# A change to a kernel

A Trainium2 kernel in raw Bass. Each change is traced through the code before it is run; then its result is given, and at the end why.

## The inputs

From the reference program:

~~~python
D_MODEL = 1024
BATCH = 1
SEQ = 1024
DEPTH = 1
DEC_BATCH = 8
DEC_SEQ = 4
PAST_LEN = 4096
PAGE_SIZE = 128
N_META = 16
MIX_WIDTH = D_MODEL
GLA_HEADS = 4
GLA_DV = MIX_WIDTH // 2 // GLA_HEADS
GLA_DK = GLA_DV // 2
GLA_GATE_RANK = 16
GLA_TAU = 16.0
GLA_CHUNK = 64
MLA_HEADS = 8
MLA_DV = MIX_WIDTH // 2 // MLA_HEADS
MLA_NOPE = 64
MLA_ROPE = 32
MLA_Q_LORA = 384
MLA_KV_LORA = 256
MLA_SCALE = (MLA_NOPE + MLA_ROPE) ** -0.5
ROPE_BASE = 10000.0
Q_BLOCK = 128
D_FF = 2816
CONV_W = 3
DN_ALPHA = (2.0 * DEPTH) ** 0.25
DN_BETA = (8.0 * DEPTH) ** -0.25
NORM_EPS = 1e-5
NEG_INF = -1e30
IN_SIZES = (GLA_HEADS * GLA_DK, GLA_HEADS * GLA_DK, GLA_HEADS * GLA_DV, GLA_HEADS * GLA_DV,
            GLA_GATE_RANK, MLA_Q_LORA, MLA_KV_LORA, MLA_ROPE)
IN_OFFSETS = tuple(int(o) for o in np.cumsum(IN_SIZES)[:-1])
IN_COLS = int(sum(IN_SIZES))
V_START = 2 * GLA_HEADS * GLA_DK
V_END = V_START + GLA_HEADS * GLA_DV
kernel_name = 'hymba_gla_mla_deepnorm_step'
~~~

The reference program's inputs, by name, type and shape:

~~~text
x_prompt: float32 [1, 1024, 1024]
x_sample: float32 [8, 4, 1024]
cache_ckv: float32 [320, 128, 256]
cache_krope: float32 [320, 128, 32]
page_table: int32 [8, 32]
state_gla: float32 [8, 4, 64, 128]
state_conv: float32 [8, 2, 2816]
meta_tokens: float32 [16, 1024]
ln_emb_g: float32 [1024]
ln_emb_b: float32 [1024]
w_in: float32 [1024, 2224]
w_gate_up: float32 [16, 256]
b_gate: float32 [256]
gla_norm_g: float32 [128]
mla_q_norm_g: float32 [384]
mla_kv_norm_g: float32 [256]
w_uq: float32 [384, 768]
w_uk: float32 [256, 512]
w_uv: float32 [256, 512]
w_o: float32 [1024, 1024]
ln1_g: float32 [1024]
ln1_b: float32 [1024]
w_ffn_in: float32 [1024, 5632]
conv_w: float32 [3, 2816]
conv_b: float32 [2816]
w_down: float32 [2816, 1024]
ln2_g: float32 [1024]
ln2_b: float32 [1024]
~~~

## The kernel

This version passes the check below. Parts that the changes do not touch are left out, as marked.

~~~python
from contextlib import ExitStack
import numpy as np
import concourse.bass as bass
from concourse import mybir
ALU = mybir.AluOpType
ACT = mybir.ActivationFunctionType
AX = mybir.AxisListType
F32 = mybir.dt.float32
F32R = mybir.dt.float32r
I32 = mybir.dt.int32
P = 128
D = 1024
KC = D // P
# ... lines 14 to 19 left out
NT = 1 + SEQ // P
# ... lines 21 to 32 left out
ALPHA = 2.0 ** 0.25
# ... lines 34 to 47 left out
def shape_constants():
# ... lines 49 to 54 left out
    for i in range(NT):
        r = slice(col0(i), col0(i) + rows(i))
# ... lines 57 to 73 left out
    s = np.ones((P, T), np.float32)
# ... lines 75 to 80 left out
def build(nc, ins, outs):
    with ExitStack() as ctx:
        base = 16512
        limit = 229344 - base
        def at(name, shape, off, dt=F32):
            n = int(np.prod(shape[1:])) * 4
            assert off + n <= limit, (name, off, n, limit)
            return nc.alloc_sbuf_tensor_at(name, list(shape), dt, offset=base + off)
        def sem(name):
            return ctx.enter_context(nc.semaphore(name))
        ps = ctx.enter_context(nc.psum_tensor("ps", [P, 8, 512], F32))
# ... lines 92 to 97 left out
        lng = at("lng", [P, D], 5440)
        lnb = at("lnb", [P, D], 9536)
# ... lines 100 to 104 left out
        O_V, O_GATE, O_ZT = E0 + 135680, E0 + 154112, E0 + 172544
        hT_hi = at("hT_hi", [P, KC, T], E0, F32R)
        hT_lo = at("hT_lo", [P, KC, T], E0 + 34304, F32R)
        W_AT = (O_RING, O_RING + 16384, O_V + 2048)
        w_raw = [at(f"w_raw{i}", [P, KC, 256], o) for i, o in enumerate(W_AT)]
        w_lo = [at(f"w_lo{i}", [P, KC, 256], o, F32R) for i, o in enumerate(W_AT)]
        w_hi = [at(f"w_hi{i}", [P, KC, 256], o + 8192, F32R) for i, o in enumerate(W_AT)]
        qg = at("qg", [P, 2, T], O_QG)
        kg = at("kg", [P, 2, T], O_QG + 8576)
        v_t = at("v_t", [P, NT, 512], O_V)
        gate_t = at("gate_t", [P, NT, 512], O_GATE)
        zt = at("zt", [P, NT, ZT], O_ZT)
        qlat = at("qlat", [P, 2, DEC_B, MH, DEC_T], 5440)
        qrs = at("qrs", [P, 2, MH, DEC_T], 7488)
        krs = at("krs", [P, NS], 8512)
        mrow = at("mrow", [P, NT, 4], 8640)
        rsum = at("rsum", [P, 4, 2], 8800)
        mx = at("mx", [P, 2, 4], 8928)
        krt = at("krt", [P, 4, NT, 16], 9536)
        qrot = [at(f"qrot{i}", [P, MH, ROPE], 9536 + 1024 * i) for i in range(2)]
        rtmp = at("rtmp", [P, 4, MH, 16], 11584)
        mhalf18 = at("mhalf18", [P, NT, 2], 9056)
        junk = at("junk", [P, QL], 11840)
        XS = 4
        xs = [at(f"xs{i}", [P, D], O_GATE + 4096 * i) for i in range(XS)]
        AB_TILES = list(range(1, NT)) + [0]
        const_loaded = sem("const_loaded")
        gain_loaded = sem("gain_loaded")
        ident_loaded = sem("ident_loaded")
        x_loaded = [sem(f"x_loaded{i}") for i in range(XS)]
        h_stored = [sem(f"h_stored{i}") for i in range(XS)]
        stats_done = sem("stats_done")
        ssq_done = sem("ssq_done")
        mla_rstd = sem("mla_rstd")
        rms_done = sem("rms_done")
        latent_stored = sem("latent_stored")
        v_zeroed = sem("v_zeroed")
        rstd_done = sem("rstd_done")
        h_ready = sem("h_ready")
        pool_step = sem("pool_step")
        dve_step = sem("dve_step")
        act_step = sem("act_step")
        turned = sem("turned")
        hi_done = sem("hi_done")
        lo_done = sem("lo_done")
        w_loaded = [sem(f"w_loaded{i}") for i in range(3)]
        w_hi_done = sem("w_hi_done")
        w_split = sem("w_split")
        group_done = sem("group_done")
        group_out = sem("group_out")
        h_res = nc.dram_tensor("h_res", (T, D), F32, kind="Internal").ap()
        steps = {"dve": 0, "pool": 0, "act": 0}
        def dve_settle(ins):
            steps["dve"] += 1
            ins.then_inc(dve_step, 1)
            nc.vector.wait_ge(dve_step, steps["dve"])
        def pool_settle(ins):
            steps["pool"] += 1
            ins.then_inc(pool_step, 1)
            nc.gpsimd.wait_ge(pool_step, steps["pool"])
        def act_settle(ins):
            steps["act"] += 1
            ins.then_inc(act_step, 1)
            nc.scalar.wait_ge(act_step, steps["act"])
        def mm3(out, a, b, start, stop):
            (ah, al), (bh, bl) = a, b
# ... lines 171 to 188 left out
        def load_x(sp, n):
# ... lines 190 to 193 left out
            if i == 0:
                sp.dma_start(xs[n % XS][0:NS, :], ins["x_sample"].rearrange("b t d -> (b t) d")).then_inc(x_loaded[n % XS], 16)
                sp.dma_start(xs[n % XS][NS:ROWS0, :], ins["meta_tokens"]).then_inc(x_loaded[n % XS], 16)
            else:
                sp.dma_start(xs[n % XS][:, :], ins["x_prompt"][0, P * (i - 1):P * i, :]).then_inc(x_loaded[n % XS], 16)
        def x_count(n):
            return 16 * (n // XS + 1) + (16 if AB_TILES[n] == 0 else 0)
        def load_w(sp, s):
            if s > S_TAIL:
                sp.wait_ge(group_done, last_group[W_SLOT.index(W_SLOT[s]) if W_TURN[s] == 1 else s - 2] + 1)
            _, c, n = SLABS[s]
            sp.dma_start(w_raw[W_SLOT[s]][:, :, 0:n],
                         ins["w_in"][:, c:c + n].rearrange("(k p) n -> p k n", p=P)).then_inc(w_loaded[W_SLOT[s]], 16)
        def w_hi_act(act, s):
            n, slot = SLABS[s][2], W_SLOT[s]
            act.wait_ge(w_loaded[slot], 16 * (W_TURN[s] + 1))
            nc.scalar.activation(w_hi[slot][:, :, 0:n], w_raw[slot][:, :, 0:n], ACT.Copy).then_inc(w_hi_done, 1)
        def w_lo_dve(dve, s):
            n, slot = SLABS[s][2], W_SLOT[s]
            dve.wait_ge(w_hi_done, s + 1)
            nc.vector.tensor_tensor(w_lo[slot][:, :, 0:n], w_raw[slot][:, :, 0:n],
                                    w_hi[slot][:, :, 0:n].bitcast(F32), ALU.subtract).then_inc(w_split, 1)
        def sp_ab(sp):
            load_x(sp, 0)
            for t, name in ((lng, "ln_emb_g"), (lnb, "ln_emb_b")):
                sp.dma_start(t[:, :], ins[name].rearrange("(a d) -> a d", a=1).broadcast_to((P, D))).then_inc(gain_loaded, 16)
            load_w(sp, 0)
            load_x(sp, 1)
            load_w(sp, 1)
            load_x(sp, 2)
            load_x(sp, 3)
            sp.dma_start(consts[:, P:C_N], ins["c_f32"][:, P:C_N]).then_inc(const_loaded, 16)
            sp.dma_start(gmask[:, :], ins["c_mask"]).then_inc(const_loaded, 16)
            sp.dma_start(kvg[:, :], ins["mla_kv_norm_g"].rearrange("(a d) -> a d", a=1).broadcast_to((P, KVL))).then_inc(const_loaded, 16)
            for name, src in (("q_norm", ins["mla_q_norm_g"]), ("b_gate", ins["b_gate"]), ("gla_norm", ins["gla_norm_g"]),
                              ("conv_w", ins["conv_w"].rearrange("j f -> (j f)")), ("conv_b", ins["conv_b"])):
                n = src.shape[0] // P
                sp.dma_start(vrow[V_ROWS[name]:V_ROWS[name] + n, :], src.rearrange("(r c) -> r c", c=P)).then_inc(const_loaded, 16)
            sp.dma_start(lane[:, :], ins["c_lane"]).then_inc(const_loaded, 16)
            sp.dma_start(ptab[:, :], ins["page_table"].rearrange("b (w q) -> (b w) q", q=16)).then_inc(const_loaded, 16)
            load_w(sp, 2)
            for i in range(4, NT):
# ... lines 236 to 241 left out
            sp.dma_start(wgu[:, :], ins["w_gate_up"]).then_inc(gla_loaded, 16)
            sp.dma_start(scanm[:, :], ins["c_scan"]).then_inc(gla_loaded, 16)
# ... lines 244 to 246 left out
        def norm_stats(j, n, x):
            st = stat[0:n, 16 * j:16 * j + 12].rearrange("p (a s) -> p a s", a=2)
            nc.vector.bn_stats(st[:, 0, :], x[:, 0:512])
            dve_settle(nc.vector.bn_stats(st[:, 1, :], x[:, 512:1024]))
            return nc.vector.bn_aggr(stat[0:n, 16 * j + 12:16 * j + 14], stat[0:n, 16 * j:16 * j + 12])
        def norm_rstd(j, n):
            r = stat[0:n, 16 * j + 14:16 * j + 15]
            pool_settle(nc.gpsimd.tensor_scalar(r, stat[0:n, 16 * j + 13:16 * j + 14], EPS, None, ALU.add))
            return nc.gpsimd.tensor_tensor(r, r, mhalf[0:n, 0:1], ALU.pow)
        def norm_apply(j, n, x, g=lng, b=lnb):
            dve_settle(nc.vector.scalar_tensor_tensor(out=x, in0=x, scalar=stat[0:n, 16 * j + 12:16 * j + 13],
                                                      in1=g[0:n, :], op0=ALU.subtract, op1=ALU.mult))
            return nc.vector.scalar_tensor_tensor(out=x, in0=x, scalar=stat[0:n, 16 * j + 14:16 * j + 15],
                                                  in1=b[0:n, :], op0=ALU.mult, op1=ALU.add)
        def dve_ab(dve):
            def low_half(j):
                i = AB_TILES[j]
                for h in range(2):
                    dve.wait_ge(hi_done, 2 * j + h + 1)
                    c, n = col0(i), rows(i)
                    nc.vector.tensor_tensor(hT_lo[:, 4 * h:4 * h + 4, c:c + n],
                                            ps[:, h, :].rearrange("p (k t) -> p k t", k=4)[:, :, 0:n],
                                            hT_hi[:, 4 * h:4 * h + 4, c:c + n].bitcast(F32),
                                            ALU.subtract).then_inc(lo_done, 1)
            for j in range(NT):
                n = rows(AB_TILES[j])
                if j == 1:
                    w_lo_dve(dve, 0)
                    low_half(0)
                dve.wait_ge(x_loaded[j % XS], x_count(j))
                norm_stats(j, n, xs[j % XS][0:n, :]).then_inc(stats_done, 1)
                if j >= 2:
                    low_half(j - 1)
                if j in (1, 6):
                    w_lo_dve(dve, {1: 1, 6: 2}[j])
                if j == 0:
                    dve.wait_ge(gain_loaded, 32)
                dve.wait_ge(rstd_done, j + 1)
                norm_apply(j, n, xs[j % XS][0:n, :]).then_inc(h_ready, 1)
            dve.wait_ge(const_loaded, N_CONST)
            nc.vector.tensor_scalar(pagef[:, :, :], ptab[:, :].unsqueeze(2).broadcast_to((2 * DEC_B, 16, 8)), 8.0, None,
                                    mult).then_inc(pages_ready, 1)
            low_half(NT - 1)
            dve.wait_ge(turned, 2 * NT + 1)
            dve_settle(nc.vector.tensor_scalar(first_row[:, :], ps[:, 1, P:P + 2 * DEC_B], lane[:, 0:1], None, add))
            nc.vector.tensor_copy(rope_at[:, :], first_row[:, :])
            for s in range(4):
                last = nc.vector.tensor_scalar(row_at[:, :, s], first_row[:, :], 4.0, float(s), mult, add)
            last.then_inc(pages_ready, 1)
            nc.vector.tensor_copy(vcol[:, :], ps[:, 1, 0:V_N]).then_inc(vcol_done, 1)
            w_lo_dve(dve, 3)
            w_lo_dve(dve, 4)
            dve.wait_ge(group_out, last_group[S_TAIL] + 1)
            dve.wait_ge(h_ready, NT)
# ... lines 301 to 303 left out
            for j, (x, y) in enumerate(((x1, cos), (x2, sin), (x2, cos), (x1, sin))):
                last = nc.vector.tensor_tensor(krt[:, j, :, :], x, y, ALU.mult)
            dve_settle(last)
            nc.vector.tensor_tensor(x1, krt[:, 0, :, :], krt[:, 1, :, :], ALU.subtract)
            nc.vector.tensor_tensor(x2, krt[:, 2, :, :], krt[:, 3, :, :], ALU.add)
            dve.wait_ge(mla_rstd, 1)
            for i in range(NT):
                x = zt[:, i, Z_Q:Z_Q + QL]
                nc.vector.tensor_scalar(x, x, mrow[:, i, 2:3], None, ALU.mult)
                x = zt[:, i, Z_C:Z_C + KVL]
                nc.vector.scalar_tensor_tensor(out=x, in0=x, scalar=mrow[:, i, 3:4], in1=kvg[:, :],
                                               op0=ALU.mult, op1=ALU.mult).then_inc(rms_done, 1)
# ... lines 316 to 322 left out
        def cumulate(dve, m):
            dve.wait_ge(log_done, m + 1)
            dve_settle(nc.vector.scalar_tensor_tensor(out=t_b[:, m, :], in0=t_x[:, m, :], scalar=0.0,
# ... lines 326 to 328 left out
            dve_settle(nc.vector.tensor_tensor_scan(t_x[:, m, :], scanm[:, :], t_b[:, m, :], 0.0, ALU.mult, ALU.add))
        def offsets(dve):
            for m in range(2):
                for run in RUNS:
                    a, b, n = run
                    x = by_run(t_x, m, run)
                    last = nc.vector.tensor_tensor(by_run(t_b, m, run), x[:, :, n - 1:n].broadcast_to((P, (b - a) // n, n)),
                                                   x, ALU.subtract)
            last.then_inc(offset_done, 1)
            for m in range(2):
                for run in RUNS:
                    a, b, n = run
                    x = by_run(t_x, m, run)
                    last = nc.vector.tensor_tensor(by_run(t_a, m, run), x,
                                                   x[:, :, n // 2:n // 2 + 1].broadcast_to((P, (b - a) // n, n)), ALU.subtract)
            last.then_inc(offset_done, 1)
        def products(dve):
            dve.wait_ge(group_out, last_group[S_K] + 1)
            dve.wait_ge(exp_done, 1)
            dve_settle(nc.vector.tensor_tensor(kd[:, :, :], kg[:, :, :], t_b[:, :, :], ALU.mult))
            dve.wait_ge(exp_done, 3)
            nc.vector.tensor_tensor(kg[:, :, :], kg[:, :, :], t_a[:, :, :], ALU.mult)
            dve.wait_ge(exp_done, 4)
            dve_settle(nc.vector.scalar_tensor_tensor(out=qb[:, :, :], in0=qg[:, :, :], scalar=GK ** -0.5, in1=t_x[:, :, :],
                                                      op0=ALU.mult, op1=ALU.mult))
            nc.vector.scalar_tensor_tensor(out=qg[:, :, :], in0=qg[:, :, :], scalar=GK ** -0.5, in1=t_e[:, :, :],
                                           op0=ALU.mult, op1=ALU.mult).then_inc(decayed, 1)
        def rstd(pool, j):
            pool.wait_ge(stats_done, j + 1)
            norm_rstd(j, rows(AB_TILES[j])).then_inc(rstd_done, 1)
        def pool_ab(pool):
            pool_settle(nc.gpsimd.memset(mhalf[:, :], -0.5))
            nc.gpsimd.memset(v_t[:, 0, :], 0.0).then_inc(v_zeroed, 1)
            nc.gpsimd.memset(zt[:, 0, :], 0.0).then_inc(v_zeroed, 1)
            for j, i in enumerate(AB_TILES):
                n = rows(i)
                x = xs[j % XS][0:n, :]
                if j == 0:
                    rstd(pool, 0)
                if j + 1 < NT:
                    rstd(pool, j + 1)
                pool.wait_ge(h_ready, j + 1)
                pool.dma_start(h_res[col0(i):col0(i) + n, :], x).then_inc(h_stored[j % XS], 16)
            pool_settle(nc.gpsimd.memset(mhalf18[:, :, :], -0.5))
            pool.wait_ge(ssq_done, 1)
            for j, n in enumerate((QL, KVL)):
                last = nc.gpsimd.tensor_scalar(mrow[:, :, 2 + j], mrow[:, :, j], 1.0 / n, EPS, ALU.mult, ALU.add)
            pool_settle(last)
# ... lines 377 to 383 left out
        def mm_group(pe, g):
            s, what = groups[g]
            kind, _, n = SLABS[s]
            if g >= MMB:
                pe.wait_ge(group_out, g - MMB + 1)
            pe.wait_ge(w_split, s + 1)
            bank = 2 + g % MMB
            w = (w_hi[W_SLOT[s]], w_lo[W_SLOT[s]])
            if kind in "qk":
                m, b = what
                c, n = NB[b]
                for k in range(KC):
                    last = mm3(ps[:, bank, 0:n], [x[:, k, P * m:P * m + P] for x in w],
                               [x[:, k, c:c + n] for x in (hT_hi, hT_lo)], k == 0, k == KC - 1)
            else:
                c = col0(what)
                for k in range(KC):
                    last = mm3(ps[:, bank, 0:n], [x[:, k, c:c + P] for x in (hT_hi, hT_lo)],
                               [x[:, k, 0:n] for x in w], k == 0, k == KC - 1)
            last.then_inc(group_done, 1)
        def pe_ab(pe):
            pe.wait_ge(ident_loaded, 16)
            g = 0
            for j, i in enumerate(AB_TILES):
                if j >= 1:
                    pe.wait_ge(lo_done, 2 * j)
                    mm_group(pe, g)
                pe.wait_ge(h_ready, j + 1)
                for h in range(2):
                    for k in range(4):
                        last = nc.tensor.transpose(ps[:, h, P * k:P * k + rows(i)],
                                                   xs[j % XS][0:rows(i), P * (4 * h + k):P * (4 * h + k) + P],
                                                   ident[0:rows(i), 0:rows(i)])
                    last.then_inc(turned, 1)
                if j >= 1:
                    mm_group(pe, g + 1)
                    g += 2
            pe.wait_ge(lo_done, 2 * NT)
            pe.wait_ge(const_loaded, N_CONST)
            pe.wait_ge(pages_ready, 1)
            nc.tensor.transpose(ps[:, 1, 0:V_N], vrow[:, :], ident[0:V_N, 0:V_N])
            n = 2 * DEC_B
# ... lines 426 to 448 left out
            c, n = NB[b]
            if j == 0:
                pe.wait_ge(gla_loaded, 32)
                pe.wait_ge(a_out, 3)
            if j >= 2:
                pe.wait_ge(gate_out, j - 1)
            nc.tensor.matmul(ps[:, j % 2, 0:n], wgu[:, P * m:P * m + P], aT[:, c:c + n], start=True, stop=True).then_inc(gate_mm, 1)
        def act_ab(act):
            act.dma_start(ident, ins["c_f32"][:, 0:P]).then_inc(ident_loaded, 16)
            def out_group(g):
                s, what = groups[g]
                kind, cw, n = SLABS[s]
                act.wait_ge(group_done, g + 1)
                if kind == "g" and cw == W_G and what == TILES[0]:
                    act.wait_ge(decayed, 1)
                if kind in "vt" and what == 0:
                    act.wait_ge(v_zeroed, 2)
                bank = 2 + g % MMB
                if kind in "qk":
                    m, b = what
                    c, n = NB[b]
                    dst = (qg if kind == "q" else kg)[:, m, c:c + n]
                    src = ps[:, bank, 0:n]
                else:
                    r = rows(what)
                    src = ps[0:r, bank, 0:n]
                    dst, c = {"v": (v_t, cw - W_V), "g": (gate_t, cw - W_G), "t": (zt, cw - W_TAIL)}[kind]
                    dst = dst[0:r, what, c:c + n]
                nc.scalar.activation(dst, src, ACT.Silu if kind == "g" else ACT.Copy).then_inc(group_out, 1)
            g = 0
            w_hi_act(act, 0)
            for j, i in enumerate(AB_TILES):
                for h in range(2):
                    act.wait_ge(turned, 2 * j + h + 1)
                    c, n = col0(i), rows(i)
                    nc.scalar.activation(hT_hi[:, 4 * h:4 * h + 4, c:c + n],
                                         ps[:, h, :].rearrange("p (k t) -> p k t", k=4)[:, :, 0:n],
                                         ACT.Copy).then_inc(hi_done, 1)
                if j == 0:
                    w_hi_act(act, 1)
                if j == 4:
                    w_hi_act(act, 2)
                if j >= 2:
                    out_group(g)
                    out_group(g + 1)
                    g += 2
# ... lines 495 to 560 left out
        t_a = at("t_a", [P, 2, T], O_GATE)
        t_e = at("t_e", [P, 2, T], O_GATE + 8576)
# ... lines 563 to 568 left out
        scanm = at("scanm", [P, T], O_GATE + 8576)
        aT = at("aT", [RANK, T], O_GATE + 12864)
# ... lines 571 to 574 left out
        catT = at("catT", [P, KC, T], E0 + 68640)
# ... lines 576 to 612 left out
        mult, add, sub = ALU.mult, ALU.add, ALU.subtract
# ... lines 614 to 618 left out
        def sp_c(sp):
            sp.wait_ge(group_done, last_group[7] + 1)
            for m in range(2):
                sp.dma_start(s_in[:, m, :, :], ins["state_gla"][:, 2 * m:2 * m + 2, :, :]
# ... lines 623 to 772 left out
        def dve_c(dve):
            dve.wait_ge(group_done, len(groups))
            dve_settle(nc.vector.memset(orow[:, :, :], 0.0))
# ... lines 776 to 795 left out
            def states(i):
                for c in range(2):
# ... lines 798 to 801 left out
                    for m in range(2):
                        last = nc.vector.scalar_tensor_tensor(
                            out=sst[(n + 1) % 4][:, m, :], in0=sst[n % 4][:, m, :], scalar=ebl[:, m, 9 + n:10 + n],
                            in1=ps[:, 2 + c, P * m:P * m + P], op0=mult, op1=add)
                    last.then_inc(state_ready, 1)
                    dve.wait_ge(state_ready, 2 + n + 1)
            def gated(i):
# ... lines 809 to 812 left out
                dve_settle(nc.vector.tensor_tensor(ogb[i % 2][0:r, :, :, :].rearrange("p m h e -> p (m h) e"),
                                                   osb[i % 2][0:r, :, :, :].rearrange("p m h e -> p (m h) e"),
                                                   gate_t[0:r, i, :].rearrange("p (h e) -> p h e", h=GH), mult))
            def scale(i):
# ... lines 817 to 819 left out
                nc.vector.tensor_tensor(x, x, orow[0:r, i % 2, 4:8].unsqueeze(2).broadcast_to((r, GH, GV)),
                                        mult).then_inc(og_ready, 1)
            mask(0)
            for s in range(9):
                last = nc.vector.tensor_scalar(vz[0][:, s, :, :].rearrange("p h e -> p (h e)"), v_t[0:ROWS0, 0, 0:256],
                                               consts[0:ROWS0, C_SEG + s:C_SEG + s + 1], None, mult)
# ... lines 826 to 829 left out
            for m in range(2):
                dve.wait_ge(u_done, m + 1)
                for b in range(DEC_B):
                    nc.vector.scalar_tensor_tensor(
                        out=s_in[:, m, b, :], in0=s_in[:, m, b, :], scalar=ebl[:, m, b:b + 1],
                        in1=ps[:, U_BANKS[m][b // 4], GV * (b % 4):GV * (b % 4) + GV], op0=mult, op1=add)
# ... lines 836 to 846 left out
        def pool_c(pool):
            for i in range(NT):
                r = rows(i)
                pool.wait_ge(osum_ready, i + 1)
                pool_settle(nc.gpsimd.tensor_scalar(orow[0:r, i % 2, 4:8], orow[0:r, i % 2, 0:4], 1.0 / GV, EPS, mult, add))
# ... lines 852 to 918 left out
        def sp_d(sp):
            sp.wait_ge(group_done, len(groups))
            sp.dma_start(w_uk[:, :, :], ins["w_uk"].rearrange("(k p) n -> p k n", p=P)).then_inc(mla_loaded, 16)
            sp.wait_ge(u_done, 2)
            sp.dma_start(w_uv_p[:, :, :], ins["w_uv"].rearrange("(k p) n -> p k n", p=P)).then_inc(mla_loaded, 16)
            sp.wait_ge(state_ready, 2)
            sp.wait_ge(state_stored, 32)
            sp.dma_start(w_uq[:, :, :, :], ins["w_uq"].rearrange("(k p) (h d) -> p k h d", p=P, d=QD)).then_inc(mla_loaded, 16)
# ... lines 927 to 1024 left out
        def dve_prep(dve):
# ... lines 1026 to 1028 left out
            for k in range(3):
                for w, a, b in ((w_uqn, 0, NOPE), (w_uqr, NOPE, QD)):
                    last = nc.vector.tensor_scalar(w[:, k, :, :], w_uq[:, k, :, a:b],
                                                   vcol[:, V_ROWS["q_norm"] + k:V_ROWS["q_norm"] + k + 1], None, mult)
            last.then_inc(uq_scaled, 1)
            for g, key in enumerate(prep):
# ... lines 1035 to 1039 left out
                if kind == "ckv":
# ... lines 1041 to 1043 left out
                    last = nc.vector.tensor_copy(kT[NOPE:QD, :, c:c + r],
                                                 ps[0:ROPE, bank, 256:256 + r].unsqueeze(1).broadcast_to((ROPE, MH, r)))
# ... lines 1046 to 1055 left out
                elif kind == "qr":
# ... lines 1057 to 1062 left out
                    cos = consts[0:r, C_COS + 16 * i:C_COS + 16 * i + 16].unsqueeze(1).broadcast_to((r, MH, 16))
                    sin = consts[0:r, C_SIN + 16 * i:C_SIN + 16 * i + 16].unsqueeze(1).broadcast_to((r, MH, 16))
                    for j, (a, b) in enumerate(((x1, cos), (x2, sin), (x2, cos), (x1, sin))):
                        last = nc.vector.tensor_tensor(rtmp[0:r, j, :, :], a, b, mult)
                    dve_settle(last)
                    nc.vector.tensor_tensor(qrot[i % 2][0:r, :, 0:16], rtmp[0:r, 0, :, :], rtmp[0:r, 1, :, :], sub)
                    last = nc.vector.tensor_tensor(qrot[i % 2][0:r, :, 16:32], rtmp[0:r, 2, :, :], rtmp[0:r, 3, :, :], add)
# ... lines 1070 to 1224 left out
        def dve_d(dve):
            dve_prep(dve)
            def maxes(k):
# ... lines 1228 to 1234 left out
                if what == "tail":
                    x, t = s[:, POS_T:SEQ], ps[:, 6 + k, X_TAIL:X_TAIL + N_META]
                    c = wide[:, SEQ:SEQ + 32]
                    last = dve_settle(nc.vector.tensor_tensor(x, x, c[:, 0:SEQ - POS_T], add))
                    nc.vector.tensor_tensor_reduce(out=s[:, 0:n], in0=s[:, 0:n], in1=wide[:, 0:1].broadcast_to((P, n)),
                                                   scale=-MLA_SCALE, scalar=-NEG, op0=add, op1=ALU.min, accum_out=m[:, 0:1])
                    dve_settle(nc.vector.tensor_tensor_reduce(out=t, in0=t, in1=c[:, SEQ - POS_T:32], scale=-MLA_SCALE, scalar=-NEG,
                                                              op0=add, op1=ALU.min, accum_out=m[:, 1:2]))
                    last = nc.vector.tensor_tensor(m[:, 2:3], m[:, 0:1], m[:, 1:2], ALU.min)
                else:
                    last = nc.vector.tensor_tensor_reduce(out=s[:, 0:n], in0=s[:, 0:n], in1=wide[:, SEQ - n:SEQ], scale=-MLA_SCALE,
                                                          scalar=-NEG, op0=add, op1=ALU.min, accum_out=m[:, 2:3])
# ... lines 1247 to 1258 left out
            def row_sums(j):
# ... lines 1260 to 1263 left out
                if what == "tail":
                    dve_settle(nc.vector.tensor_tensor(rsum[:, k, 0:1], rsum[:, k, 0:1], rsum[:, k, 1:2], add))
                    dve_settle(nc.vector.reciprocal(rinv[:, 0:1], rsum[:, k, 0:1]))
                    last = nc.vector.tensor_copy(rs[j % 2][:, :], rinv[:, 0:1].broadcast_to((P, P)))
                else:
                    a = (k - 1) % 4
                    dve_settle(nc.vector.reciprocal(rinv[:, :], rsum[:, a:a + 2, 0]))
                    last = nc.vector.tensor_copy(rs[j % 2][:, :].rearrange("p (e v) -> p e v", e=2),
                                                 rinv[:, :].unsqueeze(2).broadcast_to((P, 2, VD)))
                last.then_inc(rs_ready, 1)
            def o_copy(j):
# ... lines 1275 to 1278 left out
                if what == "tail":
                    for e in range(2):
                        a = slice(VD * e, VD * e + VD)
                        last = nc.vector.tensor_tensor(
                            catT[a, GH + 2 * p:GH + 2 * p + 2, NS + SEQ:T],
                            ps[a, bank, 0:64].rearrange("p (a q) -> p a q", a=2)[:, :, 16:32],
                            rb[j % 2][a, :].rearrange("p (a b q) -> p a b q", a=2, b=2)[:, :, e, 16:32], mult)
                else:
                    c = NS + P * what
                    last = nc.vector.tensor_tensor(catT[:, GH + p, c:c + P], ps[:, bank, 0:P], rb[j % 2][:, :], mult)
# ... lines 1289 to 1336 left out
        wo_half = [at(f"wo_half{h}", [P, 4, D], E0 + o, F32R) for h, o in enumerate((16384, 0))]
        W_ORDER = (4, 5, 6, 7, 0, 1, 2, 3)
        def wo_hi(k):
            return wo_half[k // 4][:, k % 4, :]
        wo_lo = at("wo_lo", [P, KC, D], E0 + 35840, F32R)
        wo_raw = at("wo_raw", [P, KC, D], E0 + 35840)
# ... lines 1343 to 1363 left out
        def load_latents(z):
            for b in range(4):
                nc.gpsimd.indirect_dma_start(ring_c[z % SLOTS][:, b, :, :].rearrange("p j c -> p (j c)"), None,
                                             ins["cache_ckv"].rearrange("n (p j) c -> (n p) (j c)", j=4),
                                             rows_of(z, b)).then_inc(set_loaded[z % SLOTS], 16)
        def load_rotary(q, pieces=range(4)):
            for b in pieces:
                j = 2 * (4 * (q // 2) + b) + q % 2
                nc.gpsimd.indirect_dma_start(ring_r[q % R_SLOTS][b // 2][:, b % 2, :, :].rearrange("p m c -> p (m c)"), None,
                                             ins["cache_krope"].rearrange("n (p j) c -> (n p) (j c)", j=16),
                                             bass.IndirectOffsetOnAxis(ap=rope_at[:, j:j + 1], axis=0)
                                             ).then_inc(rope_loaded[q % R_SLOTS], 16)
        def load_wo(h):
            nc.sync.dma_start(wo_raw[:, 4 * h:4 * h + 4, :], ins["w_o"][512 * h:512 * h + 512, :]
                              .rearrange("(k p) n -> p k n", p=P)).then_inc(wo_loaded[h], 16)
        def sp_e(sp):
            sp.wait_ge(prep_done, index[("qn", 3, 2)] + 1)
            sp.dma_start(wide[:, :], ins["c_wide"]).then_inc(mla_loaded, 16)
# ... lines 1382 to 1384 left out
            sp.dma_start(w_uv[:, :, :], ins["w_uv"].rearrange("(k p) n -> p k n", p=P)).then_inc(mla_loaded, 16)
# ... lines 1386 to 1412 left out
        def pe_e(pe):
# ... lines 1414 to 1428 left out
            def scores(k):
# ... lines 1430 to 1437 left out
                for c in range(3):
                    for b in range(4):
                        bb = 4 * g + b
                        r = slice(32 * b, 32 * b + 32)
# ... lines 1442 to 1571 left out
        def wo_high_part(act, k):
# ... lines 1573 to 1575 left out
            nc.scalar.activation(wo_hi(k), wo_raw[:, k, :], ACT.Copy).then_inc(wo_high, 1)
        def wo_low_part(dve, n):
            k = W_ORDER[n]
            dve.wait_ge(wo_high, n + 1)
            nc.vector.tensor_tensor(wo_lo[:, k, :], wo_raw[:, k, :], wo_hi(k).bitcast(F32), sub).then_inc(wo_split, 1)
# ... lines 1581 to 1585 left out
        def decode_out(act):
            act.wait_ge(so_turned, 3)
            nc.scalar.activation(catT[:, GH:KC, 0:NS], ps[:, 7, 0:P].rearrange("p (k t) -> p k t", k=4),
                                 ACT.Copy).then_inc(so_out, 1)
        def dve_e(dve):
            dve.wait_ge(o_out, N_JOBS)
            dve.wait_ge(latent_stored, 96)
            def maxes(k):
# ... lines 1594 to 1598 left out
                if s is None:
                    dve_settle(nc.vector.tensor_tensor(x, x, consts[:, C_SN + NS * g:C_SN + NS * g + NS], add))
                dve_settle(nc.vector.tensor_reduce(m, x, AX.X, ALU.max))
                if s is not None:
                    dve_settle(nc.vector.tensor_tensor(m, m, sst_m[:, preceding(k), M_MAX:M_MAX + 1], ALU.max))
                nc.vector.tensor_scalar(sst_m[:, k, M_NEG:M_NEG + 1], m, -MLA_SCALE, None, mult).then_inc(smax_done, 1)
# ... lines 1605 to 1613 left out
            def accumulate(k):
# ... lines 1615 to 1620 left out
                else:
                    last = nc.vector.scalar_tensor_tensor(out=l, in0=sst_m[:, preceding(k), M_L:M_L + 1], scalar=a,
                                                          in1=sst_m[:, k, M_SUM:M_SUM + 1], op0=mult, op1=add)
                dve_settle(last)
# ... lines 1625 to 1628 left out
                else:
                    last = nc.vector.scalar_tensor_tensor(out=o, in0=o, scalar=a, in1=ps[:, 7, 0:KVL], op0=mult, op1=add)
                last.then_inc(sacc_done, 1)
                dve.wait_ge(sacc_done, k + 1)
                if s == 7:
                    dve_settle(nc.vector.reciprocal(sst_m[:, k, M_SUM:M_SUM + 1], l))
                    nc.vector.tensor_scalar(o, o, sst_m[:, k, M_SUM:M_SUM + 1], None, mult).then_inc(so_scaled, 1)
# ... lines 1636 to 1657 left out
        cs_hi = [at(f"cs_hi{i}", [P, KC, P], E0 + 102944 + 8192 * i, F32R) for i in range(2)]
        cs_lo = [at(f"cs_lo{i}", [P, KC, P], E0 + 107040 + 8192 * i, F32R) for i in range(2)]
        hr = [at(f"hr{i}", [P, D], E0 + o) for i, o in enumerate((123424, 119328))]
        h1T_hi = at("h1T_hi", [P, KC, T], E0 + 127936, F32R)
        h1T_lo = at("h1T_lo", [P, KC, T], E0 + 162240, F32R)
        h1T = at("h1T", [P, KC, T], E0 + 68640)
        h1_res = nc.dram_tensor("h1_res", (T, D), F32, kind="Internal").ap()
        hr_loaded = [sem(f"hr_loaded{i}") for i in range(2)]
        wo_split = sem("wo_split")
        wo_read = sem("wo_read")
        cat_high = sem("cat_high")
        cat_split = sem("cat_split")
        mix_done = sem("mix_done")
        h1_ready = sem("h1_ready")
        h1_stored = [sem(f"h1_stored{i}") for i in range(2)]
        h1_turned = sem("h1_turned")
        h1_high = sem("h1_high")
        h1_split = sem("h1_split")
        t_summed = sem("t_summed")
        F_TILES = list(range(1, NT)) + [0]
        FIRST_UP = N_META - 4
        UP = ((FIRST_UP, 354), (FIRST_UP + 354, 354), (FIRST_UP + 708, 352))
        HALF = (T - FIRST_UP) // 2
        SUB = ((0, 266), (266, 264))
        N_META_UP = 4
        def mix_bank(i):
            return 2 * (i % 2) if i < NT - 1 else 6
        def fcol(i):
            return col0(F_TILES[i])
        def frows(i):
            return rows(F_TILES[i])
        def up_spans(i):
            if F_TILES[i]:
                return ((fcol(i), 0, P),)
            return ((FIRST_UP, 0, NS), (FIRST_UP + NS, FIRST_UP + NS, ROWS0))
        def sp_f(sp):
            sp.wait_ge(ss_done, N_S - 1)
            load_wo(0)
            sp.wait_ge(ss_done, N_S)
            for t, name in ((lng, "ln1_g"), (lnb, "ln1_b")):
                sp.dma_start(t[:, :], ins[name].rearrange("(a d) -> a d", a=1).broadcast_to((P, D))).then_inc(gain_loaded, 16)
# ... lines 1699 to 1708 left out
        def cat_hi(act, i):
            if i == 1:
                act.wait_ge(spv_done, N_S)
            if i >= 2:
                act.wait_ge(mix_done, 2 * (i - 1))
# ... lines 1714 to 1717 left out
            nc.scalar.activation(cs_hi[i % 2][:, :, 0:r], catT[:, :, c:c + r], ACT.Copy).then_inc(cat_high, 1)
        def cat_lo(dve, i):
# ... lines 1720 to 1722 left out
            nc.vector.tensor_tensor(cs_lo[i % 2][:, :, 0:r], catT[:, :, c:c + r], cs_hi[i % 2][:, :, 0:r].bitcast(F32),
# ... lines 1724 to 1746 left out
        def dve_f(dve):
            for j in range(4, KC):
                wo_low_part(dve, j)
            def h1_lo(i):
                for h in range(2):
                    dve.wait_ge(h1_high, 2 * i + h + 1)
                    for c, a, b in up_spans(i):
                        last = nc.vector.tensor_tensor(h1T_lo[:, 4 * h:4 * h + 4, c:c + b - a],
                                                       h1T[:, 4 * h:4 * h + 4, c:c + b - a],
                                                       h1T_hi[:, 4 * h:4 * h + 4, c:c + b - a].bitcast(F32), sub)
                    last.then_inc(h1_split, 1)
            def tile_sum(i):
                r = frows(i)
                x = hr[i % 2][0:r, :]
                dve.wait_ge(mix_done, 2 * (i + 1))
                dve.wait_ge(hr_loaded[i % 2], 16 * (i // 2 + 1))
                b = mix_bank(i)
                dve_settle(nc.vector.scalar_tensor_tensor(out=x, in0=x, scalar=ALPHA,
                                                          in1=ps[0:r, b:b + 2, :].rearrange("p b c -> p (b c)"),
                                                          op0=mult, op1=add))
                norm_stats(i, r, x).then_inc(stats_done, 1)
            def tile_norm(i):
                r = frows(i)
                dve.wait_ge(rstd_done, NT + i + 1)
                norm_apply(i, r, hr[i % 2][0:r, :]).then_inc(h1_ready, 1)
            cat_lo(dve, 1)
            dve.wait_ge(gain_loaded, 64)
            for i in range(NT - 1):
                tile_sum(i)
                if i + 2 < NT:
                    cat_lo(dve, i + 2)
                tile_norm(i)
                if i >= 1:
                    h1_lo(i - 1)
                if i >= 5:
                    t_sums(dve, i - 5)
# ... lines 1783 to 1788 left out
        def mix_part(i, n, h):
            k = W_ORDER[n]
            c = slice(512 * h, 512 * h + 512)
            return mm3(ps[:, mix_bank(i) + h, :], [x[i % 2][:, k, :] for x in (cs_hi, cs_lo)],
                       [wo_hi(k)[:, c], wo_lo[:, k, c]], n == 0, n == KC - 1)
        def first_mix(pe, steps):
            pe.wait_ge(cat_split, 1)
            for n in steps:
                pe.wait_ge(wo_split, n + 1)
                for h in range(2):
                    last = mix_part(0, n, h)
                    if n == KC - 1:
                        last.then_inc(mix_done, 1)
        def pe_f(pe):
            def mix(i):
# ... lines 1804 to 1806 left out
                for h in range(2):
                    for n in range(KC):
                        last = mix_part(i, n, h)
                    last.then_inc(mix_done, 1)
                    if i == 1 and h == 0:
                        decode_values(pe)
            def turn(i):
                r = frows(i)
                pe.wait_ge(h1_ready, i + 1)
                for h in range(2):
                    if i >= 1:
                        pe.wait_ge(h1_high, 2 * (i - 1) + h + 1)
                    for k in range(4):
                        last = nc.tensor.transpose(ps[:, 4 + h, P * k:P * k + r],
                                                   hr[i % 2][0:r, P * (4 * h + k):P * (4 * h + k) + P], ident[0:r, 0:r])
                    last.then_inc(h1_turned, 1)
            def last_mix():
                i = NT - 1
                pe.wait_ge(cat_split, NT)
                for n in range(KC):
                    for h in range(2):
                        last = mix_part(i, n, h)
                        if n == KC - 1:
                            last.then_inc(mix_done, 1)
                    if n in (1, 3, 5):
                        last.then_inc(wo_read, 1)
            first_mix(pe, range(3, KC))
            turn_latents(pe)
            for i in range(1, NT - 1):
                mix(i)
                turn(i - 1)
            last_mix()
            turn(NT - 2)
            up_part(pe, 0, 1, 0)
            up_part(pe, 0, 1, 1)
            pe.wait_ge(h1_split, 2 * (NT - 1))
            up_part(pe, 0, 2, 0)
            turn(NT - 1)
            up_part(pe, 0, 2, 1)
        def pool_f(pool):
            for i in range(NT):
# ... lines 1848 to 1862 left out
        t_lo = at("t_lo", [P, KC, T], E0 + 68640, F32R)
# ... lines 1864 to 1873 left out
        GAP = slice(FIRST_UP + HALF, T)
# ... lines 1875 to 1877 left out
        t_hi3 = at("t_hi3", [P, KC, T], E0 + 127936, F32R)[:, 3, GAP]
# ... lines 1879 to 1929 left out
        def load_unit(sp, c, h):
            w = ins["w_ffn_in"].rearrange("(k p) (u f) -> p k u f", p=P, u=2)
# ... lines 1932 to 1936 left out
        def sp_g(sp):
# ... lines 1938 to 1940 left out
            sp.wait_ge(mix_done, 2 * NT)
            sp.dma_start(old_rows[:, :], ins["state_conv"].rearrange("b j f -> (b j) f")).then_inc(old_loaded, 16)
# ... lines 1943 to 2027 left out
        def act_g(act):
# ... lines 2029 to 2032 left out
            act.wait_ge(mix_done, 2 * NT)
# ... lines 2034 to 2111 left out
        def late_tap(dve, c, j):
# ... lines 2113 to 2116 left out
            nc.vector.scalar_tensor_tensor(out=conv[:, :], in0=ext[:, j:j + LC],
                                           scalar=vcol[:, bass.ds(c + V_ROWS["conv_w"] + j * FC, 1)],
                                           in1=conv[:, :], op0=mult, op1=add).then_inc(conv_dve, 1)
        def gated_up(dve, c):
# ... lines 2121 to 2125 left out
            nc.vector.tensor_tensor(gst[:, 0, 0:NS].rearrange("p (b t) -> p b t", b=DEC_B),
                                    conv[:, 0:EXT].rearrange("p (b j) -> p b j", b=DEC_B)[:, :, 0:DEC_T],
                                    up[:, 0, 0:NS].rearrange("p (b t) -> p b t", b=DEC_B), mult)
            m = HALF - NS - N_META_UP
            nc.vector.tensor_tensor(gst[:, 0, NS:NS + m], conv[:, EXT:EXT + m], up[:, 0, NS + N_META_UP:HALF], mult)
            nc.vector.tensor_tensor(gst[:, 0, NS + m:n], conv[:, EXT + m:EXT + n - NS], up[:, 1, 0:n - NS - m], mult)
            nc.vector.tensor_tensor(gst[:, 1, :], conv[:, EXT + n - NS:LC], up[:, 1, n - NS - m:HALF], mult).then_inc(g_done, 1)
        def s_part(i):
            out, x, y, op = ((s_sum[0], a21, a22, add), (s_sum[1], s_sum[0], a11, sub),
# ... lines 2135 to 2145 left out
        def dve_g(dve):
# ... lines 2147 to 2177 left out
            def body(c, more):
# ... lines 2179 to 2185 left out
                for s, (c0, n) in enumerate(SUB):
                    last = nc.vector.tensor_tensor(u2[:, c0:c0 + n], ps[:, 2 + s, 0:n], p1[:, c0:c0 + n], add)
# ... lines 2188 to 2192 left out
                for s, (c0, n) in enumerate(SUB):
                    last = nc.vector.tensor_tensor(u3[:, c0:c0 + n], ps[:, 2 + s, 0:n], p1[:, c0:c0 + n], add)
                last.then_inc(acc_out, 1)
                dve.wait_ge(acc_out, acc_count(c, U3))
                for s, (c0, n) in enumerate(SUB):
                    last = nc.vector.tensor_tensor(up[:, 1, c0:c0 + n], ps[:, 4 + s, 0:n], u3[:, c0:c0 + n], add)
# ... lines 2199 to 2207 left out
                for s, (c0, n) in enumerate(SUB):
                    e = EXT + 496 + c0
                    last = nc.vector.tensor_tensor(ext[:, e:e + n], ps[:, 4 + s, 0:n], u2[:, c0:c0 + n], add)
# ... lines 2211 to 2216 left out
                for s, (c0, n) in enumerate(SUB):
                    last = nc.vector.tensor_tensor(up[:, 0, c0:c0 + n], ps[:, 2 + s, 0:n], p1[:, c0:c0 + n], add)
# ... lines 2219 to 2248 left out
        d_raw = [at(f"d_raw{i}", [P, D], o) for i, o in enumerate((6400, 10496, E0 + 8192, E0 + 12288))]
        d_hi = [at(f"d_hi{i}", [P, D], o, F32R) for i, o in enumerate((E0, E0 + 113312, E0 + 24576))]
        d_lo = [at(f"d_lo{i}", [P, D], o, F32R) for i, o in enumerate((E0 + 4096, E0 + 117408, E0 + 28672))]
# ... lines 2252 to 2255 left out
        yd = at("yd", [NS, D], E0 + 36864)
        y = [at(f"y{i}", [P, D], E0 + 152512 + 4096 * i) for i in range(6)]
        new_rows = at("new_rows", [18, DFF], E0 + 177088)
        ln2g = at("ln2g", [P, D], E0 + 188352)
        ln2b = at("ln2b", [P, D], E0 + 192448)
# ... lines 2261 to 2280 left out
        def load_d(sp, m):
            g, k = h_steps[m]
            c, n = step_cols(g)
            sp.dma_start(d_raw[m % RAW][:, :], ins["w_down"][P * k:P * k + P, :]).then_inc(d_loaded[m % RAW], 16)
# ... lines 2285 to 2303 left out
        def sp_h(sp):
# ... lines 2305 to 2310 left out
            for t, name in ((ln2g, "ln2_g"), (ln2b, "ln2_b")):
                sp.dma_start(t[:, :], ins[name].rearrange("(a d) -> a d", a=1).broadcast_to((P, D))).then_inc(gain_loaded, 16)
# ... lines 2313 to 2355 left out
        def dve_h(dve):
            def load_wait(j):
                dve.wait_ge(y_loaded[j % 4], 16 * (j // 4 + 1))
            def tile_sum(j, bank, c0=0, n=D):
                x = y[j % 6][:, c0:c0 + n]
                return nc.vector.scalar_tensor_tensor(out=x, in0=x, scalar=ALPHA,
                                                      in1=ps[:, bank:bank + 2, :].rearrange("p b c -> p (b c)")[:, c0:c0 + n],
                                                      op0=mult, op1=add)
            def decode_sum(j):
                for q in range(4):
                    last = nc.vector.tensor_copy(yd[:, 256 * q:256 * q + 256], ps[NS * q:NS * q + NS, DEC_BANK, 0:256])
                dve_settle(last)
                x = y[j % 6][0:NS, :]
                return nc.vector.scalar_tensor_tensor(out=x, in0=x, scalar=ALPHA, in1=yd[:, :], op0=mult, op1=add)
# ... lines 2370 to 2384 left out
            def tile_center(j):
# ... lines 2386 to 2390 left out
                nc.vector.scalar_tensor_tensor(out=x, in0=x, scalar=stat[0:r, 16 * j + 12:16 * j + 13],
                                               in1=ln2g[0:r, :], op0=sub, op1=mult).then_inc(dve_step, 1)
            def tile_scale(j):
# ... lines 2394 to 2397 left out
                nc.vector.scalar_tensor_tensor(out=x, in0=x, scalar=stat[0:r, 16 * j + 14:16 * j + 15],
                                               in1=ln2b[0:r, :], op0=mult, op1=add).then_inc(y_ready, 1)
# ... lines 2400 to 2403 left out
            for m in range(2, NK):
# ... lines 2405 to 2411 left out
                if k == 1:
                    group_sums(g - 1)
                    dve.wait_ge(gain_loaded, 96)
# ... lines 2415 to 2431 left out
            for h in range(2):
                dve.wait_ge(tile_done, 7 + h)
                dve_settle(tile_sum(8, 2 * PAIRS[2][1], 512 * h, 512))
                last = nc.vector.bn_stats(st[:, h, :], x[:, 512 * h:512 * h + 512])
            dve_settle(last)
# ... lines 2437 to 2573 left out
_OUTS = {"y_prompt": (1, SEQ, D), "y_sample": (DEC_B, DEC_T, D), "ckv_prompt": (1, N_META + SEQ, KVL),
# ... lines 2575 to 2577 left out
def kernel(**inputs):
# ... lines 2579 to 2585 left out
    ins = {n[3:]: nc.dram_tensor(n, a.shape, _mybir.dt.from_np(a.dtype), kind="ExternalInput").ap()
           for n, a in arrays.items()}
    outs = {n: nc.dram_tensor(f"out_{n}", s, F32, kind="ExternalOutput").ap() for n, s in _OUTS.items()}
    build(nc, ins, outs)
    r = _run(nc, [arrays], core_ids=[0])
    return tuple(r.results[0][f"out_{n}"] for n in _OUTS)
~~~

## The check

Each version is built for the chip and then run in the instruction-level simulator with its race detector on. The run must end, and the outputs must be finite and agree with the reference within bounds. A version can fail by a data race, a semaphore race, a deadlock, NaN or inf, wrong values, a read of memory that it has not written, or a refusal by the build. The simulator fills memory that was never written with NaN and refuses most reads of bytes that still belong to an earlier tile.

## Change 1, to the kernel above

~~~diff
--- before.py
+++ after.py
@@ -1680,6 +1680,7 @@
         HALF = (T - FIRST_UP) // 2
         SUB = ((0, 266), (266, 264))
         N_META_UP = 4
+        STRIP = 64
         def mix_bank(i):
             return 2 * (i % 2) if i < NT - 1 else 6
         def fcol(i):
@@ -1761,9 +1762,16 @@
                 dve.wait_ge(mix_done, 2 * (i + 1))
                 dve.wait_ge(hr_loaded[i % 2], 16 * (i // 2 + 1))
                 b = mix_bank(i)
-                dve_settle(nc.vector.scalar_tensor_tensor(out=x, in0=x, scalar=ALPHA,
+                if i < NT - 1:
+                    last = nc.vector.scalar_tensor_tensor(out=x, in0=x, scalar=ALPHA,
                                                           in1=ps[0:r, b:b + 2, :].rearrange("p b c -> p (b c)"),
-                                                          op0=mult, op1=add))
+                                                          op0=mult, op1=add)
+                else:
+                    for h in range(2):
+                        cols = slice(512 * h, 512 * h + 512)
+                        last = nc.vector.scalar_tensor_tensor(out=x[:, cols], in0=x[:, cols], scalar=ALPHA,
+                                                              in1=ps[STRIP * h:STRIP * h + r, b + h, :], op0=mult, op1=add)
+                dve_settle(last)
                 norm_stats(i, r, x).then_inc(stats_done, 1)
             def tile_norm(i):
                 r = frows(i)
@@ -1824,10 +1832,14 @@
                 i = NT - 1
                 pe.wait_ge(cat_split, NT)
                 for n in range(KC):
-                    for h in range(2):
-                        last = mix_part(i, n, h)
-                        if n == KC - 1:
-                            last.then_inc(mix_done, 1)
+                    k = W_ORDER[n]
+                    ch, cl = [x[i % 2][:, k, 0:STRIP] for x in (cs_hi, cs_lo)]
+                    for p, (c, w) in enumerate(((ch, wo_hi(k)), (cl, wo_hi(k)), (ch, wo_lo[:, k, :]))):
+                        for h in range(2):
+                            last = nc.tensor.matmul(ps[0:STRIP, 6 + h, :], c, w[:, 512 * h:512 * h + 512],
+                                                    start=n == 0 and p == 0, stop=n == KC - 1 and p == 2)
+                            if n == KC - 1 and p == 2:
+                                last.then_inc(mix_done, 1)
                     if n in (1, 3, 5):
                         last.then_inc(wo_read, 1)
             first_mix(pe, range(3, KC))
~~~

### Trace

1. The diff, hunk by hunk.
 - Hunk 1 adds the constant `STRIP = 64`.
 - Hunk 2 alters `tile_sum` in `dve_f`. Tiles i < NT-1 keep the single `scalar_tensor_tensor` over `ps[0:r, b:b + 2, :]`. Tile i = NT-1 uses two instructions of 512 columns each, with in1 `ps[STRIP * h:STRIP * h + r, b + h, :]`. `dve_settle(last)` then covers both branches. Touched: `hr[i % 2]`, PSUM banks b and b+1, `dve_step`.
 - Hunk 3 alters `last_mix` in `pe_f`. `mix_part` is replaced by explicit matmuls into `ps[0:STRIP, 6 + h, :]`, with stationary `x[i % 2][:, k, 0:STRIP]` and moving halves of `wo_hi(k)` and `wo_lo`. Touched: `cs_hi[0]`, `cs_lo[0]`, `wo_half`, `wo_lo`, banks 6 and 7, `mix_done`, `wo_read`.

2. Numbers. `SEQ` is 1024 and P is 128, so NT = 9 and the last i is 8. `F_TILES = list(range(1, NT)) + [0]` makes `F_TILES[8] = 0`. Its rows are the sample rows plus the meta rows: 8 * 4 + 16 = 48, so r = 48. `mix_bank(8)` returns 6, so b = 6.

3. Is `STRIP` in scope where it is used? It sits beside `N_META_UP` in the body of `build`, before `dve_f` and `pe_f` are defined. Both closures see it, and no other printed line binds that name.

4. Are the matmul operands written? `cat_hi` writes `cs_hi[i % 2][:, :, 0:r]`; for i = 8 that is columns 0..47 of `cs_hi[0]`. The stationary slice 0:64 also takes columns 48..63. Those were last written for tile 6, which is a full 128-row tile in the same slot. Likewise `cs_lo` columns 48..63 hold tile 6's low parts. They feed output partitions 48..63 only, since each stationary column makes one output partition. They are finite and, being after `pe.wait_ge(cat_split, NT)`, are ordered with the DVE and ACT writes. Nothing fails here.

5. Are the matmul shapes legal? Contraction is 128 partitions, stationary is 64 columns, moving is 512 columns of F32R, and output is 512 fp32 in one bank. The Trainium skill's PSUM page limits one matmul output to one bank of 512 fp32, so each instruction fits exactly. Output starts at partition 0.

6. Does the accumulation work out? For n = 0, p = 0, both h = 0 (bank 6) and h = 1 (bank 7) have `start` true. They are different banks, so neither clears the other's has-written bits. n = 0, p = 1 and p = 2 have start False and add. n runs 0..7 with three products each: 24 matmuls per bank. `stop` is at n = 7, p = 2. The products are hi·hi, lo·hi and hi·lo, the split that `mm3` receives as `(ah, al), (bh, bl)`. The body of `mm3` is left out, but these three are the expected terms. Bank 6 partitions 0..47 and bank 7 partitions 0..47 then hold the two column halves of the mix.

7. Do the semaphore counts hold? `mix_done` is incremented at n = 7, p = 2, once for h = 0 and once for h = 1: two increments, reaching 18 over nine tiles. `tile_sum(8)` waits `mix_done >= 2 * 9 = 18`. `wo_read` is incremented on `last`, which after the loops is p = 2, h = 1, for n = 1, 3, 5: three increments as before. The TensorE page states that matmuls complete in program order, so each increment covers the reads before it. No count is missing.

8. Which bytes does the new DVE read take? For h = 0: `ps[0:48, 6, :]`, written by the h = 0 matmuls. For h = 1: `ps[64:112, 7, :]`. Who wrote bank 7, partitions 64..111, in this tile? The matmul for h = 1 writes `ps[0:STRIP, 6 + h, :]`, that is `ps[0:64, 7, :]`. Partitions 64..111 are outside that range. The read offset is `STRIP * h`, while the write offset is 0 for both halves. No other printed matmul of this tile writes that strip. The second half of the sum therefore adds something other than the mix; its correct partial product stays unread in partitions 0..47.

9. What does bank 7, partitions 64..111 hold? Earlier printed accesses use it: `mm_group` uses `bank = 2 + g % MMB`; the prompt scores use banks `6 + k`; the decode section reads `ps[:, 7, 0:KVL]` and `ps[:, 7, 0:P]`. So bank 7 has been written over many partitions by earlier matmuls and holds finite leftovers in at least part of its columns. Whether all 512 columns of partitions 64..111 were written cannot be read off the printed lines, because `MMB`, `U_BANKS` and the score banks are left out. If a column was never written, an unwritten read would show instead. A 1024-position score row, `wide[:, 0:1].broadcast_to((P, n))` over `s[:, 0:n]`, spans two full banks somewhere, and the state update reads four 128-wide blocks per U bank, so full-width use of banks is common in this kernel.

10. Is the new DVE read racy? The older PE writers of bank 7 precede `last_mix` on the in-order PE queue, and DVE waits for `mix_done >= 18`. PSUM collisions go by bank and quadrant; at the time of the read the PE has finished the bank 7 matmuls, and later printed work is `turn(NT - 2)` in banks 4 and 5, then `up_part`, whose banks are left out. Nothing in the diff moves that ordering, so no race is shown.

11. Is the operand legal for VectorE? in0 is SBUF starting at partition 0, in1 is PSUM starting at 64. The VectorE page's refusal compares start partitions of SBUF inputs, and only one tensor is in SBUF. One tensor input comes from PSUM, which is within the limit. 64..111 lies inside the memory. As another case, `decode_sum` reads PSUM at `NS * q` into SBUF from partition 0. No refusal is shown.

12. Does `dve_settle(last)` cover both halves before `norm_stats`? In the tail it waits only for h = 1's completion; h = 0 is issued before it on the strict-FIFO Vector engine and writes other columns. The first `bn_stats` reads columns 0:512, with h = 1 and the settle wait in between, so it sees h = 0's result.

13. Where does the error go? `x[:, 512:1024]` for 48 rows becomes ALPHA times the residual plus leftovers. `norm_stats` takes mean and variance over all 1024 columns, so all columns of these rows are affected. `tile_norm(8)` stores them as h1, and they feed the FFN and `y_sample`. Leftover scores or latents do not match an attention output projection, so the deviation is not rounding-sized.

14. Weighing. The mismatch between `ps[0:STRIP, 6 + h, :]` and `ps[STRIP * h:STRIP * h + r, b + h, :]` is certain on every schedule. Waits, counts and legality hold, so the run is expected to end. Finite leftovers from earlier matmuls are likelier than unwritten PSUM, so the forecast is wrong values in the sample and meta rows, with NaN or an unwritten read as the lesser possibility.

Verdict before the run: it gives wrong values (chance of passing: 3 in 100).

### Result

The version produced NaN or inf.

~~~text
NonfiniteError: stat_53 has 93 nonfinite elements, 16.145833333333336%
~~~

## Trying a fix

Step 8 found this fault. The 93 nonfinite elements are 16.145833 percent of 576, or 48 rows by 12: the `bn_aggr` input of `stat` at `i = 8`. Sending the `h = 1` output to partitions 64..127 keeps the intended strips, whereas moving the read would drop them.

~~~diff
--- before.py
+++ after.py
@@ -1837,5 +1837,5 @@
                     for p, (c, w) in enumerate(((ch, wo_hi(k)), (cl, wo_hi(k)), (ch, wo_lo[:, k, :]))):
                         for h in range(2):
-                            last = nc.tensor.matmul(ps[0:STRIP, 6 + h, :], c, w[:, 512 * h:512 * h + 512],
+                            last = nc.tensor.matmul(ps[STRIP * h:STRIP * h + STRIP, 6 + h, :], c, w[:, 512 * h:512 * h + 512],
                                                     start=n == 0 and p == 0, stop=n == KC - 1 and p == 2)
                             if n == KC - 1 and p == 2:
~~~

Both halves now land where `tile_sum(8)` reads them, with rows 48..63 of each strip unread. Banks, start flags and semaphore counts stay the same. The new risk is a 64-column F32R matmul whose output starts at partition 64, or a left-out ordering of the upper strip of bank 7. The old full-width `mix_part` likely used that strip too, so the risk looks small. Chance of passing: 90 in 100.

The patched version was refused by the build.

~~~text
DOES NOT COMPILE: (Matmult: I-11299)Source Kernel "kernel:"File "kernel.py",line 1839 [INTERNAL_ERROR] [NCC_IXCG864] ISA check failed
 6# 0x000055F7CDDF759B in bin/walrus_driver
[cut]
~~~

### A second try, on top of the first

The first try named the mismatch rightly, but its patch fell short: the build now refuses the `Matmult` at line 1839 with `ISA check failed`, before any run. The only line changed was the output, now `ps[STRIP * h:STRIP * h + STRIP, 6 + h, :]`; `h = 1` makes it start at partition 64 with 64 columns. Output at `ps[0:STRIP, 6 + h, :]` had built and run. The operands are F32R, and the Trainium skill's page "PSUM — Partial Sum Buffer" says float32r matmuls force col_grp=0xf, all four column groups. An output starting in the third likely breaks that rule. A repair must keep both outputs at partition 0 and read them there. Banks 6 and 7 already separate the halves, so the offset in `tile_sum` goes; the 64-column strips, product order and split sum stay.

~~~diff
--- before.py
+++ after.py
@@ -1771,5 +1771,5 @@
                         cols = slice(512 * h, 512 * h + 512)
                         last = nc.vector.scalar_tensor_tensor(out=x[:, cols], in0=x[:, cols], scalar=ALPHA,
-                                                              in1=ps[STRIP * h:STRIP * h + r, b + h, :], op0=mult, op1=add)
+                                                              in1=ps[0:r, b + h, :], op0=mult, op1=add)
                 dve_settle(last)
                 norm_stats(i, r, x).then_inc(stats_done, 1)
@@ -1837,5 +1837,5 @@
                     for p, (c, w) in enumerate(((ch, wo_hi(k)), (cl, wo_hi(k)), (ch, wo_lo[:, k, :]))):
                         for h in range(2):
-                            last = nc.tensor.matmul(ps[STRIP * h:STRIP * h + STRIP, 6 + h, :], c, w[:, 512 * h:512 * h + 512],
+                            last = nc.tensor.matmul(ps[0:STRIP, 6 + h, :], c, w[:, 512 * h:512 * h + 512],
                                                     start=n == 0 and p == 0, stop=n == KC - 1 and p == 2)
                             if n == KC - 1 and p == 2:
~~~

The matmul line is again the form that built and ran. `tile_sum(8)` now reads partitions 0..47 of banks 6 and 7, where each half has its 24 products, after `mix_done` reaches 18. No count or address in SBUF changes. What remains is a fault that the NaN hid, such as a later stage that relied on the wider output; no printed line shows one. Chance of passing: 95 in 100.

The patched version passed the check.

The pass confirms that 64-column matmuls at partition 0, read there, give agreeing outputs; the patched version was not run on a chip. It cures the mismatch but gives up the separate partition strips. The "64-column strips" that "stay" are only the stationary slices. "A repair must keep both outputs at partition 0" is too strong: the runs refused one form at partition 64, and tried no other dtype or width for the `last_mix` matmul there. The col_grp explanation remains likely.

## Why change 1 failed

A PSUM read has to name the partitions that its matmul wrote; a later bank does not move them. The output slice fixes them, by the Trainium skill's page "TensorE: Matmul & The Clock Gate". Before the change, `mix_part` wrote all partitions of `ps[:, mix_bank(i) + h, :]`, and `tile_sum` read from partition 0 in both banks.

The second limit showed when the write was moved: the build refused this 64-column F32R output at partition 64.

A chip would be harmed by the mismatch too. The code sums the wrong partitions there, and stale data persists in PSUM; the residue, and so nonfinite values, may differ.

The trace in hindsight. Steps 8 and 13 found the fault; step 14 and the verdict chose the likelier class wrongly. Step 9 offered another failure only "If a column was never written". A third case was missed: finite leftovers too large to square.

Step 13 quoted the mean and variance without asking about magnitude. The printed code raised that question: `NEG_INF = -1e30`, the in-place `out=t` of the tail in bank `6 + k`, and `bn_stats` directly after the sum. The report names `stat`, not `hr`, so overflow in the statistics is likely, but no run shows which values were left or who wrote them.

Step 5 checked the shapes only for an output at partition 0, so its finding did not carry over to the first try.

To carry over. When a change splits a PSUM result over partition strips, compare the write's start partition with the read's for each half, and ask whether the matmul's dtype allows that start. If a stale strip feeds a variance, ask whether its finite values can overflow when squared.
